# A change to a kernel

A Trainium2 kernel in raw Bass. Each change is traced through the code before it is run; then its result is given, and at the end why.

## The inputs

From the reference program:

~~~python
D_MODEL = 1024
BATCH = 1
SEQ = 256
DEPTH = 2
SSM_WIDTH = D_MODEL // 2
SSM_GROUP = 16
SSM_GROUPS = SSM_WIDTH // SSM_GROUP
SSM_STATE = 64
ATTN_WIDTH = D_MODEL - SSM_WIDTH
ATTN_HEAD_DIM = 64
ATTN_HEADS = ATTN_WIDTH // (2 * ATTN_HEAD_DIM)
IN_COLS = SSM_WIDTH + 3 * ATTN_WIDTH
D_FF = 2752
N_EXPERTS = 8
TOP_K = 2
D_FF_EXPERT = 3584
N_DENSE = (DEPTH + 1) // 2
N_MOE = DEPTH // 2
Q_BLOCK = 128
NORM_EPS = 1e-6
STEP_MIN = 1e-3
STEP_MAX = 1e-1
kernel_name = "hymba_style_s5_diffattn_moe_encoder"
~~~

The reference program's inputs, by name, type and shape:

~~~text
x: float32 [1, 256, 1024]
g_mix: float32 [2, 1024]
w_in: float32 [2, 1024, 2048]
ssm_lambda_re: float32 [2, 2, 32, 64]
ssm_lambda_im: float32 [2, 2, 32, 64]
ssm_log_step: float32 [2, 2, 32]
ssm_b_re: float32 [2, 2, 32, 64, 16]
ssm_b_im: float32 [2, 2, 32, 64, 16]
ssm_c_re: float32 [2, 2, 32, 16, 64]
ssm_c_im: float32 [2, 2, 32, 16, 64]
ssm_d: float32 [2, 512]
w_glu: float32 [2, 512, 512]
b_glu: float32 [2, 512]
g_ssm_out: float32 [2, 512]
lambda_q1: float32 [2, 64]
lambda_k1: float32 [2, 64]
lambda_q2: float32 [2, 64]
lambda_k2: float32 [2, 64]
g_subln: float32 [2, 128]
w_out: float32 [2, 1024, 1024]
g_ffn: float32 [2, 1024]
dense_w_gate: float32 [1, 1024, 2752]
dense_w_up: float32 [1, 1024, 2752]
dense_w_down: float32 [1, 2752, 1024]
w_router: float32 [1, 1024, 8]
b_router: float32 [1, 8]
moe_w_gate: float32 [1, 8, 1024, 3584]
moe_w_up: float32 [1, 8, 1024, 3584]
moe_w_down: float32 [1, 8, 3584, 1024]
g_final: float32 [1024]
~~~

## The kernel

This version passes the check below. Parts that the changes do not touch are left out, as marked.

~~~python
import math
from contextlib import ExitStack
import numpy as np
import concourse.bass as bass
from concourse import mybir
ALU = mybir.AluOpType
ACT = mybir.ActivationFunctionType
F32 = mybir.dt.float32
F32R = mybir.dt.float32r
I32 = mybir.dt.int32
U32 = mybir.dt.uint32
AX = mybir.AxisListType
P = 128
D = 1024
KT = D // P
SEQ = 256
TT = SEQ // P
DEPTH = 2
SW = 512
FT = SW // P
GROUP, STATE = 16, 64
NG = SW // GROUP
GP = NG // 2
# ... lines 24 to 26 left out
HEADS, HD = 4, 64
DFF, DFF_E, NE = 2752, 3584, 8
# ... lines 29 to 32 left out
RING = 6
AHEAD = 4
SKIP = 3
LENT = (2, 5)
PLACE = (0, 1, 4, 2, 3, 5)
CAP = P
EPS = 1e-6
ROUND = 1.5 * 2.0 ** 23
INV2PI = 1.0 / (2.0 * math.pi)
TWOPI = 6.283185
# ... lines 43 to 58 stand in the diff
        if at == i:
            work.append((f"zqkv{k}", "A"))
            if k == 0:
                work += [(f"loc{d}", "D") for d in range(2)]
# ... lines 63 to 79 stand in the diff
UL = len(UNITS)
FIRST = {}
for _i, (_s, _) in enumerate(UNITS):
    FIRST.setdefault(_s, _i)
# ... lines 84 to 87 left out
FULL = SEQ * 2 // (CAP + 1)
def unit(l, stage, k=0):
    return l * UL + FIRST[stage] + k
def emptied(u):
    who = UNITS[u % UL][1]
    return who, (u // UL) * sum(w == who for _, w in UNITS) + sum(w == who for _, w in UNITS[:u % UL + 1])
def bank(u):
    return RING0 + u % RINGN
def pieces_before(m):
    return 3 * NC_D + 3 * NC_E * m
def encoder(nc, x, consts, rows, params, bmat, cmat, dmat, wmix, wglu, wrouter, wffn, tokens, results, out):
    with ExitStack() as ctx:
        scope = [ctx]
        def sb(name, shape, dt=F32):
            return scope[0].enter_context(nc.sbuf_tensor(name, shape, dt))
        def sem(name):
            return ctx.enter_context(nc.semaphore(name))
        ps = ctx.enter_context(nc.psum_tensor("ps", [P, 8, 512], F32))
        X = sb("X", [P, TT, D])
# ... lines 107 to 113 stand in the diff
        over = sb("over", [1, NE + 1], I32)
        tg = sb("tg", [P, TT, NE, 2])
        gates = sb("gates", [P, NE])
        slot_row = sb("slot_row", [P, 1], U32)
        token_row = sb("token_row", [P, TT, 2], U32)
        col = sb("col", [P, 96])
        scope[0] = ExitStack()
        wsplit = sb("wsplit", [P, RING, 2, PIECE], F32R)
        wh, wl = ([wsplit[:, PLACE[i], k] for i in range(RING)] for k in range(2))
        xh = sb("xh", [P, KT, SEQ], F32R)
# ... lines 124 to 146 left out
        mixw = sb("mixw", [P, 2, KT, 512])
        cyt = sb("cyt", [P, KT + 2 * FT, SEQ])
        half = [hT[:, 4 * k:4 * k + 4].rearrange("p f t -> p (f t)") for k in range(2)]
        lent = raw[:, PLACE[LENT[0]]:PLACE[LENT[-1]] + 1].rearrange("p b n -> p (b n)")
        def part(at, *shape):
            names = "abcd"[:len(shape)]
            sizes = dict(zip(names, shape))
            flat = lent[:, at * SEQ:at * SEQ + math.prod(shape) * SEQ]
            return flat.rearrange(f"p ({' '.join(names)} t) -> p {' '.join(names)} t", **sizes)
# ... lines 156 to 164 stand in the diff
        qT, kT = qk[:, 0], qk[:, 1]
        wg = qk[:].rearrange("p a (f b) t -> p (a f) (b t)", b=2)
        cat, yt, th = cyt[:, 0:KT], cyt[:, KT:KT + FT], cyt[:, KT + FT:KT + 2 * FT]
        bt = cyt[:].rearrange("p (k r) (d m) -> p k r d m", k=PAIRS, d=2)
# ... lines 169 to 182 stand in the diff
        raw_full = [sem(f"raw_full{i}") for i in range(RING)]
        block = ctx.enter_context(nc.Block())
        def chunk(l, k):
            return 6 * l + k
# ... lines 187 to 223 left out
        def at_least(eng, what, n):
            if not isinstance(n, int) or n > 0:
                eng.wait_ge(s[what], n)
        @block.sync
# ... lines 228 to 234 stand in the diff
                if k >= 2:
                    sp.wait_ge(s["unit_done"], last_use(c - 2) + 1)
                sp.dma_start(mixw[:, c % 2], wmix[l, k]).then_inc(mix_full[c % 2], 16)
            def glu(l):
                sp.wait_ge(s["unit_done"], unit(l, f"map{HEADS - 1}.1") + 1)
                sp.dma_start(wg, wglu[l]).then_inc(s["in_glu"], 16)
            def spread_u(l):
                sp.wait_ge(s["u_zero"], l + 1)
                sp.wait_ge(s["emptied_act"], emptied(unit(l, "zu", 1))[1])
                for q in range(4):
                    for j in range(2):
                        to = 64 * (q % 2) + 32 * j
                        sp.dma_start(ush[to:to + 32, q // 2:PAIRS:2, j:j + NCH],
                                     uT[32 * q:32 * q + 32, :, j * NCH:(j + 1) * NCH]).then_inc(s["in_ush"], 16)
                for q in range(4):
                    for j in range(2):
                        to = 64 * (q % 2) + 32 * (1 - j)
                        sp.dma_start(usw[to:to + 32, q // 2:PAIRS:2, :],
                                     uT[32 * q:32 * q + 32, :, j * NCH:(j + 1) * NCH]).then_inc(s["in_usw"], 16)
            def gather_y(l, ft):
                sp.wait_ge(s["g_ready"], FT * l + ft + 1)
                if ft == 0:
                    sp.wait_ge(s["in_ush"], 128 * (l + 1))
                    sp.wait_ge(s["in_usw"], 128 * (l + 1))
                for b in range(2):
                    for a in range(2):
                        for j in range(2):
                            at, to = 64 * a + 32 * j, 32 * (2 * b + a)
                            sp.dma_start(yq[to:to + 32, ft, j * NCH:(j + 1) * NCH],
                                         th[at:at + 32, ft, b * NCH:(b + 1) * NCH]).then_inc(s["in_yq_last" if ft == FT - 1 else "in_yq"], 16)
            def mixer(l, ahead, returned):
# ... lines 266 to 272 stand in the diff
                mix(l, 2)
                spread_u(l)
                mix(l, 3)
                for slot, index in ahead:
                    load(slot, index, None)
# ... lines 278 to 283 left out
                sp.wait_ge(s["c_done"], GP * (l + 1))
# ... lines 285 to 287 left out
            def load(slot, index, free):
                if free is not None:
                    sp.wait_ge(s["lo_done"], free)
                src = wffn[index] if isinstance(index, int) else wffn[bass.ds(index, 1)].rearrange("a p n -> p (a n)")
                sp.dma_start(raw[:, PLACE[slot]], src).then_inc(raw_full[slot], 16)
            first = [((q + SKIP) % RING, q) for q in range(RING)]
            mixer(0, [f for f in first if f[0] not in LENT], [f for f in first if f[0] in LENT])
            sp.dma_start(wr[:], wrouter).then_inc(s["in_wr"], 16)
# ... lines 296 to 304 left out
            sp.dma_start(results[NOROW:NOROW + 1], rows[0:1, 2 * D:3 * D]).then_inc(s["y_out"], 16)
            sp.wait_ge(s["piece_done"], base)
# ... lines 307 to 310 left out
            sp.wait_ge(s["tables_ready"], 1)
            m = sp.alloc_register("sp_pass")
            sp.reg_mov(m, NE)
            with sp.Fori(0, NE) as e:
                flag = sp.value_load(over[0:1, bass.ds(e, 1)], min_val=0, max_val=1)
                with sp.If(flag > 0):
                    n = sp.snap(m, min_val=NE, max_val=2 * NE)
                    with sp.Fori(0, 3 * NC_E // RING) as g:
# ... lines 319 to 321 left out
                    sp.reg_add(m, m, 1)
            for t in range(TT):
                sp.wait_ge(s["final_ready"], t + 1)
                sp.dma_start(out[:, t], hn[:, t]).then_inc(s["out_done"], 16)
# ... lines 326 to 331 stand in the diff
                    b = i % 2
                    pool.wait_ge(s["scanned"], n + 1)
                    if n >= 2:
                        pool.wait_ge(s["c_done"], n - 1)
                    nc.gpsimd.tensor_tensor(ro[:, b, 0], st[:, n % 3], trig[:, n % 3, 0:1, :].to_broadcast([P, 2, SEQ]),
# ... lines 337 to 343 left out
            pool.dma_start(ybuf[:], rows[:, 0:D]).then_inc(s["gain_in"], 16)
            pool.wait_ge(s["hn_out"], TT)
            pool.dma_start(tokens.rearrange("(p t) d -> p t d", t=TT), hn[:]).then_inc(s["in_tokens"], 16)
            pool.wait_ge(s["in_tokens"], 16)
            def fetch(dst, table, row):
                return pool.indirect_dma_start(dst, None, table, bass.IndirectOffsetOnAxis(row, 0))
            for e in range(1, NE):
                pool.wait_ge(s["meta_out"], e + 1)
                pool.wait_ge(s["gathered"], e)
                fetch(half[0], tokens, slot_row[:]).then_inc(s["in_rows"], 16)
            pool.wait_ge(s["gathered"], NE)
            pool.wait_ge(s["lists_ready"], 1)
            pool.wait_ge(s["y_out"], 16 * NE)
            for t in range(TT):
                if t:
                    pool.wait_ge(s["result_added"], 2 * t)
                for k in range(2):
                    fetch(half[k], results, token_row[:, t, k:k + 1]).then_inc(s["in_results"], 16)
            pool.wait_ge(s["result_added"], 2 * TT)
            pool.dma_start(half[0], rows[:, D:2 * D]).then_inc(s["final_gain"], 16)
        @block.scalar
        def _(act):
            chain = [0]
            def link(ins):
                chain[0] += 1
                ins.then_inc(s["act_chain"], 1)
                act.wait_ge(s["act_chain"], chain[0])
            def full(u):
                act.wait_ge(s["unit_done"], u + 1)
# ... lines 373 to 390 left out
            def norm_empty(l, stage, gain):
                for k in (1, 3):
# ... lines 393 to 397 left out
                    ins.then_inc(s["emptied_act"], 1)
            def phases(l, i):
# ... lines 400 to 403 left out
                for d in range(2):
                    turn = small[:, 4, 2 * i + d:2 * i + d + 1]
                    c = slice(d * NCH, (d + 1) * NCH)
                    nc.scalar.activation(phase[:, 0, c], cst[:, C_T:C_T + NCH], ACT.Copy, scale=turn)
                    ins = nc.scalar.activation(phase[:, 1, c], cst[:, C_T:C_T + NCH], ACT.Identity, bias=col[:, 17:18],
                                               scale=turn)
                chain[0] += 1
                ins.then_inc(s["act_chain"], 1)
            def nearest(l, i):
                act.wait_ge(s["act_chain"], chain[0])
                if GP * l + i >= 2:
                    act.wait_ge(s["trig_ready"], GP * l + i - 1)
                nc.scalar.activation(turns[:, i % 2], phase[:], ACT.Copy, bias=ROUND).then_inc(s["phase_ready"], 1)
            def trigs(l, i, between=None):
# ... lines 418 to 421 left out
                nc.scalar.activation(trig[:, n % 3, 0], turns[:, i % 2, 1], ACT.Sin, scale=-TWOPI)
                if between:
                    between()
                nc.scalar.activation(trig[:, n % 3, 1], turns[:, i % 2, 0], ACT.Sin, scale=-TWOPI)
                nc.scalar.activation(trig[:, n % 3, 2], turns[:, i % 2, 0], ACT.Sin,
                                     scale=TWOPI).then_inc(s["trig_ready"], 1)
            def gelu_tanh(l, ft):
                act.wait_ge(s["gin"], FT * l + ft + 1)
# ... lines 430 to 446 stand in the diff
                    full(u)
                    nc.scalar.activation(cat[:, FT + h], ps[:, bank(u), 0:SEQ], ACT.Copy, scale=col[:, 15:16])
                    nc.scalar.activation(osq[:, h // 2, h % 2], ps[:, bank(u), 0:SEQ],
                                         ACT.Square).then_inc(s["emptied_act"], 1)
            def upper(stack, j, g):
                q, slot = stack.piece(j, g), stack.slot(j)
                act.wait_ge(raw_full[slot], stack.loads(j, g))
                at_least(act, "piece_done", q - (RING - 1))
                nc.scalar.activation(wh[slot], raw[:, PLACE[slot]], ACT.Copy).then_inc(s["hi_done"], 1)
            def stream(stack, nt, more, hooks=None, middle=None):
                w = nt * P
                def hidden_upper(c, g):
                    act.wait_ge(s["turned"], stack.chunk(c, g) + 1)
                    nc.scalar.activation(hidh[:, :, 0:w], ps[:, 6, 0:2 * w].rearrange("p (a t) -> p a t", a=2),
                                         ACT.Copy).then_inc(s["hid_hi"], 1)
                def step(j, g, kind, c):
# ... lines 463 to 470 left out
                    if kind == "B":
                        k = stack.chunk(c, g)
                        act.wait_ge(s["piece_done"], stack.piece(j, g) + 1)
# ... lines 474 to 481 left out
                        ins.then_inc(s["silu_done"], 1)
# ... lines 483 to 485 left out
            for l in range(DEPTH):
# ... lines 487 to 491 left out
                nc.scalar.activation(small[:, 0], pr[:, Q_LS:Q_LS + ST], ACT.Exp).then_inc(s["small_act"], 1)
# ... lines 493 to 495 left out
                nc.scalar.activation(col[:, 12:14], col[:, 10:12], ACT.Exp).then_inc(s["small_act"], 1)
                act.wait_ge(s["small_dve"], 2 * l + 2)
                nc.scalar.activation(small[:, 5:7], small[:, 7:9], ACT.Sin, scale=-TWOPI).then_inc(s["small_act"], 1)
                if l == 0:
                    act.wait_ge(s["in_cst"], 16)
                phases(l, 0)
                nearest(l, 0)
                for k in range(2):
                    u = unit(l, "zu", k)
                    full(u)
                    nc.scalar.activation(uT[:, 2 * k:2 * k + 2, :], ps[:, bank(u)].rearrange("p (a t) -> p a t", a=2),
                                         ACT.Copy).then_inc(s["emptied_act"], 1)
                for k in range(PAIRS):
                    u = unit(l, "bt", k)
                    full(u)
                    nc.scalar.activation(bw[:, k], ps[:, bank(u)].rearrange("p (r d m) -> p r d m", r=2, d=2),
                                         ACT.Copy).then_inc(s["emptied_act"], 1)
                phases(l, 1)
                trigs(l, 0, lambda: nearest(l, 1))
                for i in range(STEPS):
                    if i + 2 < GP:
                        phases(l, i + 2)
                        trigs(l, i + 1, lambda: nearest(l, i + 2))
                    elif i + 1 < GP:
                        trigs(l, i + 1)
                    for k in range(6):
                        if ZQKV_AT[k] != i - 1:
                            continue
                        u = unit(l, f"zqkv{k}")
# ... lines 525 to 543 stand in the diff
                act.wait_ge(s["c_done"], GP * (l + 1))
                upper(stack, 0, 0)
                upper(stack, 1, 0)
                for k in range(2):
                    u = unit(l, "glu", k)
                    full(u)
                    for j in range(2):
                        f = 2 * k + j
                        ins = nc.scalar.activation(th[:, f], ps[:, bank(u), j * 256:j * 256 + 256], ACT.Tanh,
                                                   bias=col[:, 20 + f:21 + f], scale=0.25)
                    ins.then_inc(s["emptied_act"], 1)
                act.wait_ge(s["gss_done"], l + 1)
                nc.scalar.activation(col[:, 32:34], ps[:, 2, 0:TT], ACT.Sqrt, bias=col[:, 19:20],
                                     scale=1.0 / SW).then_inc(s["gss_root"], 1)
                ffn_squares(l)
                if l == 0:
                    for k in range(4):
                        u = unit(l, "fnorm", k)
                        full(u)
                        for j in range(2):
                            f = 2 * k + j
                            ins = nc.scalar.activation(xh[:, f], ps[:, bank(u), j * 256:j * 256 + 256], ACT.Copy,
                                                       scale=par[:, l, Q_GFFN + f:Q_GFFN + f + 1])
                        ins.then_inc(s["xh_part"], 1)
                    act.wait_ge(s["xl_part"], 4)
                    nc.scalar.activation(col[:, 90:91], col[:, 17:18], ACT.Copy).then_inc(s["emptied_act"], 2)
# ... lines 570 to 577 left out
            nc.scalar.activation(col[:, 44:46], col[:, 40:42], ACT.Exp).then_inc(s["ex_done"], 1)
            def gather(m):
                act.wait_ge(s["gathered"], m + 1)
                nc.scalar.activation(xh[:, :, 0:CAP], ps[:, 4:6].rearrange("p b (a t) -> p (b a) t", a=4),
                                     ACT.Copy).then_inc(s["xh_done"], 1)
# ... lines 583 to 587 left out
            def ship(p):
                act.wait_ge(s["acc_act"], p + 1)
                act.wait_ge(s["acc_dve"], p + 1)
                to = results[p * CAP:(p + 1) * CAP] if isinstance(p, int) else results[bass.ds(p * CAP, CAP)]
# ... lines 592 to 626 left out
        def _(dve):
            chain = [0]
            def link(ins):
                chain[0] += 1
                ins.then_inc(s["dve_chain"], 1)
                dve.wait_ge(s["dve_chain"], chain[0])
            def full(u):
                dve.wait_ge(s["unit_done"], u + 1)
            ts, tt, stt = nc.vector.tensor_scalar, nc.vector.tensor_tensor, nc.vector.scalar_tensor_tensor
# ... lines 636 to 673 left out
            def scalars(l):
# ... lines 675 to 681 left out
                nc.vector.reduce_sum(col[:, 10:12], trig[:, 0, 0, 0:2 * HD].rearrange("p (a d) -> p a d", a=2),
                                     axis=AX.X).then_inc(s["small_dve"], 1)
# ... lines 684 to 755 left out
            def local(l):
                dve.wait_ge(s["in_d"], 16 * (l + 1))
                for d in range(2):
                    u = unit(l, f"loc{d}")
                    full(u)
                    for a in range(2):
                        at, to = 64 * a + 32 * d, 64 * a + 32 * (1 - d)
# ... lines 763 to 771 left out
            def gelu_in(l, ft):
                dve.wait_ge(s["c_done"], GP * l + 4 * (ft + 1))
# ... lines 774 to 778 left out
            def gelu_out(l, ft):
                dve.wait_ge(s["gtanh"], FT * l + ft + 1)
                stt(th[:, ft], th[:, ft], 1.0, ps[:, 2 + ft % 2, 0:SEQ], ALU.add, ALU.mult).then_inc(s["g_ready"], 1)
            def rotate_in(l, i):
# ... lines 783 to 791 left out
                tt(bu, bu, trig[:, n % 3, 0:1, :].to_broadcast([P, 2, SEQ]), ALU.mult).then_inc(s["bu_turned"], 1)
# ... lines 793 to 797 left out
            def scan(l, i):
# ... lines 799 to 802 left out
                for d in range(2):
                    decay = small[:, 16, 2 * i + d:2 * i + d + 1].to_broadcast([P, NCH])
                    for r in range(2):
                        c = r * SEQ + d * NCH
                        ins = nc.vector.tensor_tensor_scan(st[:, n % 3, r, d * NCH:(d + 1) * NCH], decay,
                                                           ps[:, i % 2, c:c + NCH], 0.0, ALU.mult, ALU.add)
                ins.then_inc(s["scanned"], 1)
# ... lines 810 to 851 stand in the diff
                tt(wl[slot], raw[:, PLACE[slot]], wh[slot].bitcast(F32), ALU.subtract).then_inc(s["lo_done"], 1)
            def stream(stack, nt, more, hooks=None, middle=None):
                w = nt * P
                def hidden_lower(c, g):
# ... lines 856 to 858 left out
                def step(j, g, kind, c):
# ... lines 860 to 867 left out
                    if kind == "B":
                        k = stack.chunk(c, g)
                        dve.wait_ge(s["silu_done"], k + 1)
# ... lines 871 to 879 left out
            for l in range(DEPTH):
# ... lines 881 to 886 left out
                turn_b(l)
                fold_c(l)
                if l == 0:
                    dve.wait_ge(s["in_cst"], 16)
# ... lines 891 to 896 stand in the diff
                        scan(l, i)
                    if i + 2 < GP:
                        fracs(l, i + 2)
# ... lines 900 to 914 stand in the diff
                        gelu_out(l, i // 4 - 1)
                stack = Stack(None if l == 0 else 0)
                lower(stack, 0, 0)
                lower(stack, 1, 0)
                for k in range(2):
                    dve.wait_ge(s["emptied_act"], emptied(unit(l, "glu", k))[1])
                    f = slice(2 * k, 2 * k + 2)
                    link(stt(yt[:, f], th[:, f], 1.0, yq[:, f], ALU.add, ALU.mult))
                    for f in range(2 * k, 2 * k + 2):
                        ins = ts(cat[:, f], yt[:, f], par[:, l, Q_GSSM + f:Q_GSSM + f + 1], None, ALU.mult)
                    ins.then_inc(s["cat_ready"], 1)
# ... lines 926 to 930 left out
                for k in range(4):
# ... lines 932 to 934 left out
                    xs = X[:, t, (k % 2) * 512:(k % 2) * 512 + 512]
                    stt(xs, ps[:, bank(u)], col[:, 92 + t:93 + t], xs, ALU.mult, ALU.add).then_inc(s["emptied_dve"], 1)
# ... lines 937 to 939 left out
                else:
# ... lines 941 to 949 left out
                    nc.vector.memset(col[:, 62:63], 0.0).then_inc(s["emptied_dve"], 2)
                ffn_scale(l)
                if l == 0:
# ... lines 953 to 955 left out
                    for t in range(TT):
# ... lines 957 to 960 left out
                        xs = X[:, t].rearrange("p (a n) -> p a n", a=2)
# ... lines 962 to 1002 left out
            def full_experts():
# ... lines 1004 to 1006 left out
                for k in range(FULL):
                    least = col[0:1, 57 + k:58 + k]
                    link(nc.vector.tensor_reduce(least, key, axis=AX.X, op=ALU.min))
                    if k < FULL - 1:
                        link(ts(rt[0:1, 3, 0], key, least, None, ALU.is_gt))
                        link(tt(key, key, rt[0:1, 3, 0], ALU.mult))
                    else:
                        link(ts(least, least, 256.0, 8.0 * 273, ALU.mult, ALU.add))
                link(stt(col[0:1, 58:59], col[0:1, 58:59], 16.0, col[0:1, 57:58], ALU.mult, ALU.add))
# ... lines 1016 to 1022 stand in the diff
                at = rt[:, 6]
                link(ts(tmp, e8, -1.0, None, ALU.is_lt))
                link(ts(lg, at, float(CAP), None, ALU.is_lt))
                link(tt(tmp, tmp, lg, ALU.mult))
                link(stt(lg, e8, float(CAP), at, ALU.mult, ALU.add))
                link(ts(lg, lg, float(CAP), None, ALU.add))
                link(tt(tmp, tmp, lg, ALU.mult))
                for k, chosen in enumerate((oh0, oh1)):
# ... lines 1031 to 1033 left out
                nc.vector.tensor_copy(token_row[:].rearrange("p t k -> p k t"),
                                      col[:, 40:44].rearrange("p (k t) -> p k t", k=2)).then_inc(s["lists_ready"], 1)
            def meta_out(m):
                dve.wait_ge(s["meta_done"], m + 1)
                if not isinstance(m, int) or m >= 2:
                    dve.wait_ge(s["in_rows"], 16 * (m - 1))
                nc.vector.tensor_copy(slot_row[:], ps[:, 7, 0:1])
                nc.vector.tensor_copy(gates[:, one(m)], ps[:, 7, 1:2]).then_inc(s["meta_out"], 1)
            def add_results(t):
                dve.wait_ge(s["in_results"], 32 * (t + 1))
                for k in range(2):
                    tt(X[:, t], X[:, t], half[k], ALU.add).then_inc(s["result_added"], 1)
# ... lines 1046 to 1059 left out
            def gather(m):
                dve.wait_ge(s["xh_done"], m + 1)
                tt(xl[:, :, 0:CAP], ps[:, 4:6].rearrange("p b (a t) -> p (b a) t", a=4),
                   xh[:, :, 0:CAP].bitcast(F32), ALU.subtract).then_inc(s["xl_done"], 1)
            def add(m):
                for k in range(2 * TT):
                    dve.wait_ge(s["scattered"], 2 * TT * (m - LAST) + (k + 1))
                    xs = X[:, k // 2, (k % 2) * 512:(k % 2) * 512 + 512]
# ... lines 1068 to 1127 left out
        def _(pe):
            mm = nc.tensor.matmul
# ... lines 1130 to 1163 left out
            def turn_b(l):
                pe.wait_ge(s["lamb_ready"], l + 1)
                for k in range(PAIRS):
                    u = unit(l, "bt", k)
                    free(u)
                    for r in range(2):
                        for d in range(2):
                            at = (2 * r + d) * P
# ... lines 1172 to 1185 left out
            def local(l, d):
# ... lines 1187 to 1193 left out
                ins.then_inc(s["unit_done"], 1)
            def outputs(l, i):
# ... lines 1196 to 1198 left out
                if i % 4 == 0 and FT * l + ft >= 2:
                    pe.wait_ge(s["g_ready"], FT * l + ft - 1)
# ... lines 1201 to 1203 left out
                for d in range(2):
                    for r in range(2):
# ... lines 1206 to 1208 left out
                        ins = mm(ps[q:q + 64, 2 + ft % 2, c:c + NCH], cw[:, r, 2 * i + d, :], a, start=False,
                                 stop=(d == 1 and r == 1), tile_position=(0, q))
                ins.then_inc(s["c_done"], 1)
            def attention(l, stage):
                u, h = unit(l, stage), int(stage.split(".")[0][-1])
                free(u)
                if stage[:3] == "map":
# ... lines 1216 to 1251 stand in the diff
                if fs[0] == 0:
                    free(u)
                for f in fs:
                    for j in range(2):
                        n = 2 * k + j
                        ins = mm(ps[:, bank(u), j * 256:j * 256 + 256], wg[:, f, n * P:(n + 1) * P], yq[:, f],
                                 start=(f == 0 and j == 0), stop=(f == FT - 1 and j == 1))
                if fs[-1] == FT - 1:
                    ins.then_inc(s["unit_done"], 1)
            def output(l, k, fs):
# ... lines 1262 to 1268 left out
                if fs[-1] == FT - 1:
                    ins.then_inc(s["unit_done"], 1)
            def zqkv(l, k):
# ... lines 1272 to 1276 left out
                else:
# ... lines 1278 to 1282 left out
                    ins.then_inc(s["unit_done"], 1)
            def stream(stack, nt, after_d0=None, middle=None):
                halves = ((xh, wh), (xl, wh), (xh, wl))
                def turn(c, g):
# ... lines 1287 to 1292 left out
                def step(j, g, kind, c):
# ... lines 1294 to 1299 left out
                    if kind == "D":
                        pe.wait_ge(s["hid_lo"], k + 1)
                        first, last = j == 4 and isinstance(g, int) and g == 0, j == 3 * stack.n - 1
# ... lines 1303 to 1305 left out
                        for a, t in order:
                            for i, (x2, w2) in enumerate(((hidh, wh), (hidl, wh), (hidh, wl))):
                                for n in range(2):
                                    at = a * D + n * 512
# ... lines 1310 to 1461 left out
def constants():
# ... lines 1463 to 1471 left out
    c[:, C_E8:C_E8 + 16] = np.tile(np.arange(NE) - NE, 2)
    return c
def kernel(**inputs):
# ... lines 1475 to 1539 left out
    results = nc.dram_tensor("results", (NOROW + 1, D), F32).ap()
    out = nc.dram_tensor("y_out", (P, TT, D), F32, kind="ExternalOutput").ap()
# ... lines 1542 to 1544 left out
~~~

## The check

Each version is built for the chip and then run in the instruction-level simulator with its race detector on. The run must end, and the outputs must be finite and agree with the reference within bounds. A version can fail by a data race, a semaphore race, a deadlock, NaN or inf, wrong values, a read of memory that it has not written, or a refusal by the build. The simulator fills memory that was never written with NaN and refuses most reads of bytes that still belong to an earlier tile. The race detector takes semaphore waits and drains, with what follows from them, as order. Queue order serves between TensorE's matmuls and transposes, except in the row-tile case below; on another engine it does not order a compute instruction's write after an earlier compute instruction's read, whatever the distance. It also counts as data races, when nothing orders them, two engines on one PSUM bank and 32-partition quadrant, reads included; two matmuls from different row tiles of one tiling mode into one bank and quadrant; and two Pool instructions in which different Q7 cores both read or both write the same 16 partitions, the cores being counted from each operand's start partition. A wait on an engine's compute instruction covers its earlier compute instructions. Most reads of SBUF or PSUM bytes last written under another tensor's name are refused, padding included.

## Change 1, to the kernel above

~~~diff
--- before.py
+++ after.py
@@ -43,16 +43,17 @@
 GELU_C = math.sqrt(2.0 / math.pi)
 LINIT = [0.8 - 0.6 * math.exp(-0.3 * i) for i in range(DEPTH)]
 SLOPES = [2.0 ** (-8.0 * (h + 1) / HEADS) for h in range(HEADS)]
-C_ID, C_ONE, C_TRI, C_DIST, C_T, C_E8 = 0, 128, 256, 384, 896, 1024
+C_ID, C_ONE, C_TRI, C_T, C_E8, C_DIST = 0, 128, 256, 384, 512, 528
 C_N = 1040
 Q_GMIX, Q_GFFN, Q_D, Q_BGLU, Q_GSSM, Q_GSUB, Q_LRE, Q_LIM, Q_LS, Q_LQ, Q_BR = 0, 8, 16, 20, 24, 28, 29, 61, 93, 125, 381
 Q_N = Q_BR + NE
 ZQKV_AT = (0, 1, 3, 4, 6, 8)
 LOCAL_AT = 0
 HEAD_AT = [6, 8, 10, 12]
-T_EXP, T_PROBS, T_TURN, T_OUT = 2, 3, 4, 5
-ATN_AT = [HEAD_AT[2 * b + 1] + T_OUT + 1 for b in range(HEADS // 2)]
-STEPS = max(GP + 3, ATN_AT[-1] + 4)
+T_EXP, T_SUMS, T_DIAG, T_TURN, T_OUT = 1, 2, 3, 4, 5
+OMS_AT = [HEAD_AT[2 * b + 1] + T_OUT + 1 for b in range(HEADS // 2)]
+ATN_AT = [OMS_AT[0] + 2, OMS_AT[1] + 1]
+STEPS = max(GP + 3, ATN_AT[-1] + 3)
 def beside(i):
     work = []
     for k, at in enumerate(ZQKV_AT):
@@ -63,17 +64,16 @@
     for h in range(HEADS):
         at = i - HEAD_AT[h]
         if at == 0:
-            work += [(f"map{h}.{m}", "D") for m in range(2)]
+            work += [(f"map{h}.{m}", "A") for m in range(2)]
         elif at == T_TURN:
             work.append((f"turn{h}", "A"))
         elif at == T_OUT:
             work.append((f"head{h}", "A"))
-    for b, first in enumerate(ATN_AT):
-        if i == first:
+    for b in range(HEADS // 2):
+        if i == OMS_AT[b]:
             work.append((f"oms{b}", "A"))
-        if first <= i < first + 2:
-            n = 4 * (i - first)
-            work += [(f"atn{2 * b + k // 4}.{k % 4}", "D") for k in range(n, n + 4)]
+        if 0 <= i - ATN_AT[b] < 2:
+            work += [(f"atn{b}.{2 * (i - ATN_AT[b]) + k}", "D") for k in range(2)]
     return work
 UNITS = ([("norm", "D"), ("norm", "A")] * 2 + [("zu", "A")] * 2 + [("bt", "A")] * PAIRS
          + [w for i in range(STEPS) for w in beside(i)] + [("glu", "A")] * 2 + [("out", "D")] * 4 + [("fnorm", "D"), ("fnorm", "A")] * 2)
@@ -107,7 +107,8 @@
         hn = sb("hn", [P, TT, D])
         hT = sb("hT", [P, KT, SEQ])
         raw = sb("raw", [P, RING, PIECE])
-        cst = sb("cst", [P, C_N])
+        cst = sb("cst", [P, C_DIST])
+        exact = sb("exact", [P, P + TT * SEQ], F32R)
         par = sb("par", [P, DEPTH, Q_N])
         wr = sb("wr", [P, KT, NE])
         rt = sb("rt", [P, 8, TT, NE])
@@ -156,9 +157,9 @@
         ri2 = part(0, 2)
         st = part(2, 3, 2)
         ro = part(8, 2, 2, 2)
-        S = hn[:, 0].rearrange("p (m q t) -> p m q t", m=2, q=TT)
-        A = hn[:, 1].rearrange("p (h q t) -> p h q t", h=2, q=TT)
-        AT = hT[:, 0:4].rearrange("p (h k) t -> p h k t", h=2)
+        S = hn[:].rearrange("p h (m q t) -> p h m q t", m=2, q=TT)
+        AT = hT[:, 0:2]
+        diag = hT[:, 2:4].rearrange("p m (q t) -> p m q t", q=TT)
         osq = hT[:, 4:8].rearrange("p (k a) t -> p k a t", k=2)
         ctmp = lent.rearrange("p (r i n) -> p r i n", r=2, n=32)
         btmp = lent[:, 0:8 * SEQ].rearrange("p (r d k a h) -> p r d k a h", r=2, d=2, k=PAIRS, a=2)
@@ -169,14 +170,15 @@
         bth = cyt[:].rearrange("p (k r) (d a j h) -> p k r d a j h", k=PAIRS, d=2, a=2, j=2)
         ident = cst[:, C_ID:C_ID + P]
         ones = cst[:, C_ONE:C_ONE + P]
+        identr, distr = exact[:, 0:P], exact[:, P:P + TT * SEQ]
         names = """in_x0 in_x1 in_cst in_par in_b in_c in_glu in_wr out_done unit_done emptied_act emptied_dve act_chain
             dve_chain sumsq rstd hn_ready small_act small_dve cw_ready phase_ready frac_ready trig_ready bu_ready
             bu_read bu_turned ri_ready scanned summed c_done gin gtanh g_ready gss_done gss_root qs_ready
-            score_ready exp_done att_ready cat_ready hi_done lo_done piece_done xh_done xl_done silu_done
+            score_ready sums_ready diag_ready normed cat_ready hi_done lo_done piece_done xh_done xl_done silu_done
             hv_ready turned hid_hi hid_lo dense_added lg_done routed_exp ex_done picked weighed gathered wt_done
             wt_ready acc_act acc_dve scattered added mixer_done gain_in sel_ready pos_done tables_ready xh_ready
             final_ready products in_d u_zero in_ush in_usw lamb_ready in_yq in_yq_last in_id fsumsq frstd xh_part xl_part scale_ready dense_half
-            hn_out in_tokens tg_ready meta_done meta_out in_rows in_results y_out lists_ready
+            hn_out in_tokens tg_ready meta_done meta_out in_rows in_results y_out lists_ready in_exact
             result_added final_gain""".split()
         s = {n: sem(n) for n in names}
         mix_full = [sem(f"mix_full{i}") for i in range(2)]
@@ -228,7 +230,7 @@
         def _(sp):
             for t in range(TT):
                 sp.dma_start(X[:, t], x[:, t]).then_inc(s[f"in_x{t}"], 16)
-            sp.dma_start(cst[:, 0:C_DIST], consts[:, 0:C_DIST]).then_inc(s["in_id"], 16)
+            sp.dma_start(cst[:, 0:C_T], consts[:, 0:C_T]).then_inc(s["in_id"], 16)
             sp.dma_start(par[:], params).then_inc(s["in_par"], 16)
             def mix(l, k):
                 c = chunk(l, k)
@@ -266,7 +268,7 @@
                 mix(l, 0)
                 sp.dma_start(cyt[:], bmat[l]).then_inc(s["in_b"], 16)
                 if l == 0:
-                    sp.dma_start(cst[:, C_DIST:C_N], consts[:, C_DIST:C_N]).then_inc(s["in_cst"], 16)
+                    sp.dma_start(cst[:, C_T:C_DIST], consts[:, C_T:C_DIST]).then_inc(s["in_cst"], 16)
                 mix(l, 1)
                 sp.dma_start(cw[:], cmat[l]).then_inc(s["in_c"], 16)
                 sp.dma_start(loc[:], dmat[l]).then_inc(s["in_d"], 16)
@@ -326,6 +328,8 @@
             sp.wait_ge(s["out_done"], 16 * TT)
         @block.gpsimd
         def _(pool):
+            pool.dma_start(identr, consts[:, C_ID:C_ID + P]).then_inc(s["in_exact"], 16)
+            pool.dma_start(distr, consts[:, C_DIST:C_DIST + TT * SEQ]).then_inc(s["in_exact"], 16)
             for l in range(DEPTH):
                 for i in range(GP):
                     n = GP * l + i
@@ -430,17 +434,30 @@
                 nc.scalar.activation(th[:, ft], th[:, ft], ACT.Tanh, scale=GELU_C).then_inc(s["gtanh"], 1)
             def attention(l, h, at):
                 if at == T_EXP:
+                    if h >= 2:
+                        full(unit(l, f"turn{h - 2}"))
                     for m in range(2):
                         act.wait_ge(s["score_ready"], 2 * (HEADS * l + h) + m + 1)
+                        pb = ps[:, bank(unit(l, f"map{h}.{m}"))]
                         for q in range(TT):
                             c = 4 * (h % 2) + 2 * m + q
-                            ins = nc.scalar.activation(S[:, m, q], S[:, m, q], ACT.Exp, bias=col[:, 64 + c:65 + c],
+                            ins = nc.scalar.activation(S[:, h % 2, m, q], pb[:, q * SEQ:(q + 1) * SEQ], ACT.Exp,
+                                                       bias=col[:, 64 + c:65 + c], scale=-SLOPES[h],
                                                        accum_out=col[:, 72 + c:73 + c])
-                    ins.then_inc(s["exp_done"], 1)
+                        ins.then_inc(s["emptied_act"], 1)
+                elif at == T_DIAG:
+                    act.wait_ge(s["sums_ready"], HEADS * l + h + 1)
+                    if h:
+                        full(unit(l, f"turn{h - 1}"))
+                    for m in range(2):
+                        for q in range(TT):
+                            c = 80 + 4 * (h % 2) + 2 * m + q
+                            ins = nc.scalar.activation(diag[:, m, q], ident, ACT.Copy, scale=col[:, c:c + 1])
+                    ins.then_inc(s["diag_ready"], 1)
                 elif at == T_TURN:
                     u = unit(l, f"turn{h}")
                     full(u)
-                    nc.scalar.activation(AT[:, h % 2], ps[:, bank(u)].rearrange("p (k t) -> p k t", k=TT),
+                    nc.scalar.activation(AT, ps[:, bank(u)].rearrange("p (k t) -> p k t", k=TT),
                                          ACT.Copy).then_inc(s["emptied_act"], 1)
                 elif at == T_OUT:
                     u = unit(l, f"head{h}")
@@ -525,19 +542,26 @@
                         full(u)
                         pb = ps[:, bank(u)]
                         if k < 4:
-                            dst = (qT, kT)[k // 2][:, 2 * (k % 2):2 * (k % 2) + 2, :]
-                            nc.scalar.activation(dst, pb.rearrange("p (a t) -> p a t", a=2), ACT.Copy,
-                                                 scale=(HD ** -0.5 if k < 2 else 1.0)).then_inc(s["emptied_act"], 1)
+                            h = 2 * (k % 2)
+                            if k < 2:
+                                for a in range(2):
+                                    ins = nc.scalar.activation(qT[:, h + a], pb[:, a * SEQ:(a + 1) * SEQ], ACT.Copy,
+                                                               scale=-HD ** -0.5 / SLOPES[h + a])
+                            else:
+                                ins = nc.scalar.activation(kT[:, h:h + 2, :], pb.rearrange("p (a t) -> p a t", a=2), ACT.Copy)
+                            ins.then_inc(s["emptied_act"], 1)
                         else:
                             nc.scalar.activation(v[:, k - 4], pb, ACT.Copy).then_inc(s["emptied_act"], 1)
-                    if i - 1 in ATN_AT:
-                        b = ATN_AT.index(i - 1)
+                    if i - 1 in OMS_AT:
+                        b = OMS_AT.index(i - 1)
                         u = unit(l, f"oms{b}")
                         full(u)
-                        nc.scalar.activation(col[:, 24 + 4 * b:28 + 4 * b], ps[:, bank(u), 0:2 * TT], ACT.Sqrt,
+                        nc.scalar.activation(osq[:, b], ps[:, bank(u)].rearrange("p (a t) -> p a t", a=2), ACT.Sqrt,
                                              bias=col[:, 18:19], scale=1.0 / (2 * HD)).then_inc(s["emptied_act"], 1)
-                    for h in range(HEADS):
-                        attention(l, h, i - HEAD_AT[h])
+                    for at in (T_EXP, T_DIAG, T_TURN, T_OUT):
+                        for h in range(HEADS):
+                            if i == HEAD_AT[h] + at:
+                                attention(l, h, at)
                     if i % 4 == 1 and 1 < i < GP + 2:
                         gelu_tanh(l, i // 4 - 1)
                 stack = Stack(None if l == 0 else 0)
@@ -810,42 +834,28 @@
             def score(l, h, m):
                 u = unit(l, f"map{h}.{m}")
                 full(u)
-                if HEADS * l + h:
-                    dve.wait_ge(s["att_ready"], HEADS * l + h)
-                dist = cst[:, C_DIST:C_DIST + TT * SEQ].rearrange("p (a t) -> p a t", a=TT)
-                stt(S[:, m], dist, -SLOPES[h], ps[:, bank(u)].rearrange("p (a t) -> p a t", a=TT),
-                    ALU.mult, ALU.add).then_inc(s["emptied_dve"], 1)
-                dve.wait_ge(s["emptied_dve"], emptied(u)[1])
-                c = 64 + 4 * (h % 2) + 2 * m
-                link(nc.vector.reduce_max(col[:, 34:36], S[:, m], axis=AX.X))
-                ts(col[:, c:c + 2], col[:, 34:36], -1.0, None, ALU.mult).then_inc(s["score_ready"], 1)
-            def attend(l, h):
-                b = h % 2
-                dve.wait_ge(s["exp_done"], HEADS * l + h + 1)
-                if h >= 2:
-                    dve.wait_ge(s["unit_done"], unit(l, f"turn{h - 2}") + 1)
-                link(nc.vector.reciprocal(col[:, 80:84], col[:, 72 + 4 * b:76 + 4 * b]))
-                link(ts(col[:, 82:84], col[:, 82:84], col[:, 14:15], None, ALU.mult))
-                for q in range(TT):
-                    ins = ts(A[:, b, q], S[:, 1, q], col[:, 82 + q:83 + q], None, ALU.mult)
-                link(ins)
-                for q in range(TT):
-                    ins = stt(A[:, b, q], S[:, 0, q], col[:, 80 + q:81 + q], A[:, b, q], ALU.mult, ALU.add)
-                ins.then_inc(s["att_ready"], 1)
+                c, least = 64 + 4 * (h % 2) + 2 * m, col[:, 34 + 2 * m:36 + 2 * m]
+                at_least(dve, "score_ready", 2 * (HEADS * l + h) + m - 1)
+                link(nc.vector.tensor_reduce(least, ps[:, bank(u)].rearrange("p (a t) -> p a t", a=TT), axis=AX.X, op=ALU.min))
+                ts(col[:, c:c + 2], least, SLOPES[h], None, ALU.mult).then_inc(s["score_ready"], 1)
+            def sums(l, h):
+                c = 4 * (h % 2)
+                dve.wait_ge(s["emptied_act"], emptied(unit(l, f"map{h}.1"))[1])
+                link(nc.vector.reciprocal(col[:, 80 + c:84 + c], col[:, 72 + c:76 + c]))
+                ts(col[:, 82 + c:84 + c], col[:, 82 + c:84 + c], col[:, 14:15], None, ALU.mult).then_inc(s["sums_ready"], 1)
+            def head_norm(l, b):
+                dve.wait_ge(s["emptied_act"], emptied(unit(l, f"oms{b}"))[1])
+                heads = cat[:, FT + 2 * b:FT + 2 * b + 2]
+                link(nc.vector.reciprocal(osq[:, b], osq[:, b]))
+                tt(heads, heads, osq[:, b], ALU.mult).then_inc(s["normed"], 1)
             def attention_out(l, b, at):
-                if at == 0:
-                    dve.wait_ge(s["emptied_act"], emptied(unit(l, f"oms{b}"))[1])
-                    link(nc.vector.reciprocal(col[:, 84 + 4 * b:88 + 4 * b], col[:, 24 + 4 * b:28 + 4 * b]))
-                for n in range(4 * at, 4 * at + 4):
-                    h, k = 2 * b + n // 4, n % 4
-                    u = unit(l, f"atn{h}.{k}")
+                for k in range(2 * at, 2 * at + 2):
+                    u = unit(l, f"atn{b}.{k}")
                     full(u)
-                    if h:
-                        dve.wait_ge(s["emptied_dve"], emptied(unit(l, f"atn{h - 1}.{k}"))[1])
-                    t = k // 2
-                    c = 84 + TT * h + t
-                    xs = X[:, t, (k % 2) * 512:(k % 2) * 512 + 512]
-                    stt(xs, ps[:, bank(u)], col[:, c:c + 1], xs, ALU.mult, ALU.add).then_inc(s["emptied_dve"], 1)
+                    if b:
+                        dve.wait_ge(s["emptied_dve"], emptied(unit(l, f"atn{b - 1}.{k}"))[1])
+                    xs = X[:, k // 2, (k % 2) * 512:(k % 2) * 512 + 512]
+                    tt(xs, xs, ps[:, bank(u)], ALU.add).then_inc(s["emptied_dve"], 1)
             def lower(stack, j, g):
                 dve.wait_ge(s["hi_done"], stack.piece(j, g) + 1)
                 slot = stack.slot(j)
@@ -891,6 +901,9 @@
                 fracs(l, 0)
                 fracs(l, 1)
                 for i in range(STEPS):
+                    for h in range(HEADS):
+                        if i == HEAD_AT[h] + T_SUMS:
+                            sums(l, h)
                     if i < GP:
                         rotate_in(l, i)
                         add_in(l, i)
@@ -900,15 +913,14 @@
                     if i == LOCAL_AT + 1:
                         local(l)
                     for h in range(HEADS):
-                        if i == HEAD_AT[h] + T_PROBS:
-                            attend(l, h)
-                    for h in range(HEADS):
                         if i == HEAD_AT[h] + 1:
                             score(l, h, 0)
                             score(l, h, 1)
-                    for b, first in enumerate(ATN_AT):
-                        if first < i <= first + 2:
-                            attention_out(l, b, i - first - 1)
+                    for b in range(HEADS // 2):
+                        if i == OMS_AT[b] + 1:
+                            head_norm(l, b)
+                        if 0 < i - ATN_AT[b] <= 2:
+                            attention_out(l, b, i - ATN_AT[b] - 1)
                     if i % 4 == 1 and 1 < i < GP + 2:
                         gelu_in(l, i // 4 - 1)
                     if i % 4 == 2 and 2 < i < GP + 3:
@@ -1016,7 +1028,7 @@
                 link(tt(col[0:1, 59:60], col[0:1, 59:60], col[0:1, 58:59], ALU.add))
                 nc.vector.tensor_copy(over[:, NE:NE + 1], col[0:1, 59:60]).then_inc(s["tables_ready"], 1)
             def token_tables():
-                ids = cst[:, C_DIST:C_DIST + TT * SEQ].rearrange("p (a t) -> p a t", a=TT)[:, :, 0:1]
+                ids = distr.bitcast(F32).rearrange("p (a t) -> p a t", a=TT)[:, :, 0:1]
                 nc.vector.tensor_copy(tg[:, :, :, 0], ids.to_broadcast([P, TT, NE]))
                 nc.vector.tensor_copy(tg[:, :, :, 1], gate).then_inc(s["tg_ready"], 1)
             def row_lists():
@@ -1216,36 +1228,39 @@
                     m = int(stage[-1])
                     if h == 0:
                         empty_wait(unit(l, "zqkv3"))
+                        pe.wait_ge(s["in_exact"], 32)
                     r = slice(HD * m, HD * m + HD)
                     for q in range(TT):
-                        ins = mm(ps[:, bank(u), q * 256:q * 256 + 256], qT[r, h, q * P:(q + 1) * P], kT[r, h, :],
-                                 start=True, stop=True)
+                        to = ps[:, bank(u), q * 256:q * 256 + 256]
+                        mm(to, identr, distr[:, q * SEQ:(q + 1) * SEQ], start=(q == 0), stop=False)
+                        ins = mm(to, qT[r, h, q * P:(q + 1) * P], kT[r, h, :], start=False, stop=(q == TT - 1))
                 elif stage[:4] == "turn":
-                    pe.wait_ge(s["att_ready"], HEADS * l + h + 1)
+                    pe.wait_ge(s["diag_ready"], HEADS * l + h + 1)
                     for kt in range(TT):
                         for q in range(TT):
-                            ins = nc.tensor.transpose(ps[:, bank(u), kt * 256 + q * P:kt * 256 + (q + 1) * P],
-                                                      A[:, h % 2, q, kt * P:(kt + 1) * P], ident)
+                            at = kt * 256 + q * P
+                            for m in range(2):
+                                ins = mm(ps[:, bank(u), at:at + P], S[:, h % 2, m, q, kt * P:(kt + 1) * P], diag[:, m, q],
+                                         start=(m == 0), stop=(m == 1))
                 elif stage[:4] == "head":
                     empty_wait(unit(l, "zqkv5"))
                     empty_wait(unit(l, f"turn{h}"))
                     for kt in range(TT):
-                        ins = mm(ps[:, bank(u), 0:SEQ], v[:, kt, h * P:(h + 1) * P], AT[:, h % 2, kt],
+                        ins = mm(ps[:, bank(u), 0:SEQ], v[:, kt, h * P:(h + 1) * P], AT[:, kt],
                                  start=(kt == 0), stop=(kt == TT - 1))
                 elif stage[:3] == "oms":
                     empty_wait(unit(l, f"head{2 * h + 1}"))
-                    for a in range(2):
-                        for t in range(TT):
-                            c = TT * a + t
-                            ins = mm(ps[:, bank(u), c:c + 1], osq[:, h, a, t * P:(t + 1) * P], ones[:, 0:1],
-                                     start=True, stop=True)
+                    ins = mm(ps[:, bank(u)], ones, osq[:, h], start=True, stop=True)
                 else:
                     k = int(stage[-1])
                     c, t = chunk(l, 4 + k % 2), k // 2
                     if h == 0 and k < 2:
                         mix_wait(pe, c)
-                    ins = mm(ps[:, bank(u), :], cat[:, FT + h, t * P:(t + 1) * P], mixw[:, c % 2, FT + h, :],
-                             start=True, stop=True)
+                    pe.wait_ge(s["normed"], HEADS // 2 * l + h + 1)
+                    for a in range(2):
+                        f = FT + 2 * h + a
+                        ins = mm(ps[:, bank(u), :], cat[:, f, t * P:(t + 1) * P], mixw[:, c % 2, f, :],
+                                 start=(a == 0), stop=(a == 1))
                 ins.then_inc(s["unit_done"], 1)
             def glu(l, k, fs):
                 u = unit(l, "glu", k)
~~~

### Trace

1. Hunks in order.
 - Constants reordered: `C_DIST` is now 528. New `T_*`, `OMS_AT`, `ATN_AT`, `STEPS`.
 - `beside`: map units become "A"; atn units drop to 4 per pair.
 - `cst` shrinks; new F32R tensor `exact`.
 - `S` takes all of `hn`; `AT` and `diag` take half of `hT[:,0:4]` each.
 - Semaphores `sums_ready`, `diag_ready`, `normed`, `in_exact` replace `exp_done`, `att_ready`.
 - Sync reloads `cst` split at `C_T`; Pool loads `exact`.
 - ScalarE: exp from PSUM, diag build, q scaling, oms Sqrt into `osq`.
 - VectorE: min instead of max, `sums`, `head_norm`, plain atn add; `ids` from `distr`.
 - PE: distance through `identr`, turn as matmul against `diag`, full oms, paired atn.

2. Layout. `C_T` is 384 to 512, `C_E8` 512 to 528, `C_DIST` 528 to 1040 = `C_N`. `cst` holds 528 columns, loaded as 0:384 and 384:528, so ident, ones, tri, t and e8 are all written. `exact` is 128+512 = 640 columns, written in full by two Pool DMAs. Per partition the net growth is 2560−2048 = 512 bytes; the total cannot be formed.

3. Is the fp32 to float32r DMA legal? The Trainium skill's DMA page says a float32r destination always casts and that a cast needs the GpSimd queue; `pool.dma_start(identr, ...)` is on that queue. Identity and whole-number distances up to 255 survive rounding. Both DMAs raise `in_exact`, and PE waits for 32, the full sum. `token_tables` on VectorE has no direct wait, but VectorE has waited on map `unit_done`, which follows that PE wait.

4. Score arithmetic. PSUM holds dist − qk/(8·slope). Exp uses `scale=-SLOPES[h]`, giving qk/8 − slope·dist. The maximum is −slope·min, and the bias is `least * SLOPES[h]`, its negative. Correct.

5. Accumulation flags for map. q=0 identr has start, clearing the bank; the q=0 qT matmul adds. q=1 identr has no start: its columns' bits are clear, so it overwrites; its qT matmul adds. Row tiles: identr is the 128-row mode, qT a 64-row tile. Within one map unit only one 64-row tile (m fixed) appears, so no two row tiles of one mode meet within the unit; between units that share a bank, `free(u)` waits.

6. Does ScalarE empty "A" units in unit order? With HEAD_AT 6, 8, 10, 12 the units are: step 6 zqkv4, map0; 8 zqkv5, map1; 10 turn0, map2; 11 head0; 12 turn1, map3; 13 head1; 14 turn2, oms0; 15 head2; 16 turn3, atn0.0-1; 17 head3, atn0.2-3; 18 oms1; 19-20 atn1. ScalarE: 7 zqkv4, exp0; 9 zqkv5, exp1, diag0; 10 turn0; 11 exp2, head0; 12 turn1; 13 exp3, diag2, head1; 14 turn2; 15 oms0, diag3, head2; 16 turn3; 17 head3; 19 oms1. Orders agree, and each map increments once per m. VectorE empties atn at 17, 18, 20, 21; `STEPS` = max(19, 22) = 22 reaches 21.

7. PSUM map bank: VectorE reads it with the min, ScalarE reads after `score_ready`, which comes from `ts` after the linked min. PE reuses after `emptied_act`. All three uses are chained, so no bank conflict.

8. `hT` reuse: is `diag` at step 9 written while zqkv5 still reads `hT`? At i=9 ScalarE runs the zqkv loop first, with `full(u)` for zqkv5 (ZQKV_AT 8), then T_DIAG. Closed. Next diag: `full(turn{h-1})`. Single `AT`: turn1's copy does `full(turn1)`; turn1 (step 12) is after head0 (step 11) on PE, so head0's read is finished. The same holds for heads 2 and 3.

9. `S` reuse: exp h≥2 does `full(turn{h-2})`. Turn waits `diag_ready`, which covers the earlier exp on ScalarE. In layer 1, `hn` is refilled before norm; exp follows map units that come after. VectorE's later writes follow `full(atn...)`, after all turns.

10. Column scratch. Col 64+: rewritten by score(h) after sums(h−2), which waited on exp(h−2)'s `emptied_act`. Col 72+: exp(h+2) at step HEAD+5 comes after diag(h), which waited `sums_ready`. Col 80+: sums(h+2) waits exp(h+2), behind diag(h). `least`: m=0, h=1 waits `score_ready` ≥ 1, the earlier m=0 `ts`; m=1 waits 2. Correct counts. Whether col 36:38 is held by other code lies in lines left out.

11. Turn: out = Sᵀ·diag, so S is transposed with queries scaled by 1/sum, the second map also by col 14 as before. Each 128-column group starts at m=0 and adds at m=1 before the next start, so cleared bits lose nothing.

12. oms and `head_norm`: ones × osq puts the sum on every partition, 512 columns in one bank. ScalarE overwrites `osq[:, b]` after `full(oms)`. VectorE waits for that, reciprocal is linked, then `tt` normalises both heads and raises `normed`. PE waits `HEADS // 2 * l + h + 1`: 1, 2, then 3, 4. The moving operand is `[P,2,256]` against a `[P,512]` output: equal element counts; the Trainium skill does not say that shapes must match.

13. Atn: `start=(a == 0)`, `stop=(a == 1)` per bank. The b=1 add waits for b=0's add. The out add follows the linked glu `stt`, which covers atn adds.

14. Deadlock? Turn0 (PE 10) needs diag0 (ScalarE 9), sums(0) (VectorE 8), exp0 (ScalarE 7), score (VectorE 7), map0 (PE 6): descending. Sums(2) at VectorE 12 needs exp2 at ScalarE 11, which precedes head0 there. Atn1 (PE 19) needs head_norm (VectorE 19), oms1 Sqrt (ScalarE 19), oms1 (PE 18). No cycle. `last_use` and `empty_wait` are left out; an old atn name in them cannot be ruled out.

15. Forecast: no fault found. The riskiest new access is the single-buffered `AT` and `diag` over `hT`; `full(unit(l, f"turn{h - 1}"))` and the zqkv5 `full(u)` before T_DIAG close it for `diag`, and the `AT` copy's own `full(u)` for `turn{h}` closes the reuse of `AT`. A pass is expected.

Verdict before the run: it passes the check (chance of passing: 80 in 100).

### Result

The version passed the check. It also gave the right result on a Trainium2 chip.

## Why change 1 passed

A near version failed with a data race:

~~~text
PsumBankConflict: PSUM bank conflict (core 0): PE WRITE(ps) and the earlier Activation READ(ps) both use PSUM bank 7, partitions 0-31, and nothing orders them: the earlier instruction is Activation instruction #164 and engine PE is only synchronized with Activation instructions through #162.
Prior Instruction I-1002 : ACT Activation out=[dt.float32@hn_set+256:[[2048, 128], [1, 256]], dt.float32@col_set+73:[[96, 128], [1, 1]]] in=[dt.float32@ps_set+3840:[[4096, 128], [1, 256]], dt.float32@col_set+65:[[96, 128], [1, 1]], -0.015625, 0] func=ActivationFunctionType.Exp  update:S[emptied_act]++1
[cut]
~~~

From that version to this one:

~~~diff
--- before.py
+++ after.py
@@ -559,6 +559,8 @@
                         nc.scalar.activation(osq[:, b], ps[:, bank(u)].rearrange("p (a t) -> p a t", a=2), ACT.Sqrt,
                                              bias=col[:, 18:19], scale=1.0 / (2 * HD)).then_inc(s["emptied_act"], 1)
-                    for h in range(HEADS):
-                        attention(l, h, i - HEAD_AT[h])
+                    for at in (T_EXP, T_DIAG, T_TURN, T_OUT):
+                        for h in range(HEADS):
+                            if i == HEAD_AT[h] + at:
+                                attention(l, h, at)
                     if i % 4 == 1 and 1 < i < GP + 2:
                         gelu_tanh(l, i // 4 - 1)
~~~

ScalarE frees PSUM banks through one counter: `emptied(u)` gives the count that PE waits for, and it assumes that ScalarE empties its units in the order of `UNITS`. The change makes the map units "A", emptied by the Exp, so ScalarE must keep that order too.

At i = 11 head 2 is at `T_EXP`, head 1 at `T_DIAG` and head 0 at `T_OUT`. `beside` lists map2 at step 10 and head0 at step 11. `for at in (T_EXP, T_DIAG, T_TURN, T_OUT)` runs exp2 before head0, so the increments match the unit order.

The near version went by head: `attention(l, h, i - HEAD_AT[h])`. There head0's Square raised `emptied_act` first, so the count that stands for map2.0 was met before its Exp ran. The message names that Exp: scale -0.015625 is `-SLOPES[2]`, and `col` 65 and 73 mean m = 0, q = 1. PE then wrote bank 7 while the read was unordered. The PE unit is not named; its sync through #162 likely comes from `diag_ready`. The bank rule stands in the check, and the Trainium skill states it for the chip: two engines may not use one bank and quadrant at once.

The trace in hindsight. The forecast was right. Step 6 decided it: it sets ScalarE's emptying order beside the unit order and has exp2 before head0 at step 11, the pair that the near version swapped. It does not quote the loop over `at`, and it leaves out diag1 at step 11, which raises no `emptied_act`.

Step 15 ranked `AT` and `diag` as the riskiest access, whereas the near version broke at the emptying order.

Step 8 rested on zqkv lines left out, step 10 left open whether col 36:38 is held elsewhere, and step 14 left `last_use` and `empty_wait` open. The pass shows no failure from these; the separate chip run also gave the right result. Step 12's operand shape was accepted.

To carry over. When a change moves PSUM units to another engine whose bank releases share one ordered counter, list that engine's increments within each step and check that they follow the order in which the counter's formula numbers the units.
